# A change to a kernel

A Trainium2 kernel in Tile for eight cores. Each change is traced through the code before it is run; then its result is given, and at the end why.

## The inputs

From the reference program:

~~~python
D_MODEL = 4096
BATCH = 1
SEQ = 256
DEPTH = 1
N_META = 16
ATTN_HEADS = 16
HEAD_DIM = 128
D_ATTN = ATTN_HEADS * HEAD_DIM
D_CONV = D_MODEL - D_ATTN
CONV_GROUPS = 16
CONV_WIDTH = 3
D_MIX = D_ATTN + D_CONV
D_IN = 4 * D_ATTN + 4 * D_CONV
Q_BLOCK = 128
EPS = 1e-6
kernel_name = "hymba_stickbreak_shortconv_hybrid"
_drawn_inputs = setup_float32
def setup_float32(seed: int = 0) -> dict:
    key = jax.random.key(0)
    ks = jax.random.split(key, 10)
    f32 = jnp.float32
    x = jax.random.normal(ks[0], (BATCH, SEQ, D_MODEL), f32)
    meta_tokens = jax.random.normal(ks[1], (N_META, D_MODEL), f32)
    norm_g = 1.0 + 0.01 * jax.random.normal(ks[2], (DEPTH, D_MODEL), f32)
    w_in = jax.random.normal(ks[3], (DEPTH, D_MODEL, D_IN), f32) * (D_MODEL ** -0.5)
    conv_w = jax.random.normal(ks[4], (DEPTH, CONV_WIDTH, D_CONV), f32) * (CONV_WIDTH ** -0.5)
    attn_norm_g = 1.0 + 0.01 * jax.random.normal(ks[5], (DEPTH, D_ATTN), f32)
    conv_norm_g = 1.0 + 0.01 * jax.random.normal(ks[6], (DEPTH, D_CONV), f32)
    w_out = jax.random.normal(ks[7], (DEPTH, D_MIX, D_MODEL), f32) * (D_MIX ** -0.5)
    final_norm_g = 1.0 + 0.01 * jax.random.normal(ks[8], (D_MODEL,), f32)
    return {"x": x, "meta_tokens": meta_tokens, "norm_g": norm_g, "w_in": w_in,
            "conv_w": conv_w, "attn_norm_g": attn_norm_g, "conv_norm_g": conv_norm_g,
            "w_out": w_out, "final_norm_g": final_norm_g}
def setup_float32(seed=0):
    import zlib
    import numpy as np
    out = dict(_drawn_inputs(seed))
    spreads = {}
    factors = {'norm_g': 4.176, 'attn_norm_g': 8.0, 'conv_norm_g': 8.0, 'final_norm_g': 5.659}
    for name, (base, spread) in spreads.items():
        noise = np.random.default_rng([zlib.crc32(name.encode()), seed]).standard_normal(out[name].shape)
        drawn = base * np.exp(spread * noise) if base else spread * noise
        out[name] = __import__('jax').numpy.asarray(drawn.astype(out[name].dtype))
    for name, factor in factors.items():
        out[name] = (out[name] * factor).astype(out[name].dtype)
    return out
def setup_inputs():
    return {k: jnp.asarray(v).astype(jnp.bfloat16) for k, v in setup_float32(0).items()}
~~~

## The kernel

This version passes the check below.

~~~python
from concourse import bass, mybir, masks
F32 = mybir.dt.float32
BF16 = mybir.dt.bfloat16
ALU = mybir.AluOpType
ACTF = mybir.ActivationFunctionType
ENG = mybir.EngineType
P = 128
D = 4096
KT = D // P
NM = 16
SEQ = 256
NTOK = NM + SEQ
OC = 512
CUTS = (((0, 256), (256, 512)), ((0, 384), (384, 512)))
EPS = 1e-6
GROUPS = (8, 8, 8, 8)
def input_shard_spec():
    ax = ("core_a", "core_b", "hbm")
    return {
        "conv_w": (None, None, ax),
        "attn_norm_g": (None, ax),
        "conv_norm_g": (None, ax),
        "w_out": (None, None, ax),
        "final_norm_g": (ax,),
    }
def kernel(tc, ins, outs):
    nc = tc.nc
    x, meta, norm_g, w_in = ins["x"], ins["meta_tokens"], ins["norm_g"], ins["w_in"]
    conv_w, ang, cng = ins["conv_w"], ins["attn_norm_g"], ins["conv_norm_g"]
    w_out, fng = ins["w_out"], ins["final_norm_g"]
    out = outs[0]
    pid = nc.sync.partition_id()
    wo_view = w_out[0].rearrange("(j p) c -> p j c", p=P)
    grp = []
    k0 = 0
    for s in GROUPS:
        grp.append((k0, s, k0 * P))
        k0 += s
    with (
        tc.sbuf_pool(name="const", bufs=1) as cp,
        tc.sbuf_pool(name="wts", bufs=26) as wp,
        tc.sbuf_pool(name="work", bufs=1) as sp,
        tc.psum_pool(name="ps", bufs=1) as pp,
        tc.manual_schedule(engines={ENG.PE, ENG.SP}),
    ):
        B = [pp.tile([P, 512], F32, name=f"bank{i}") for i in range(8)]
        def tmp(shape, dtype, tag, bufs=2):
            return sp.tile(shape, dtype, name=tag, tag=tag, bufs=bufs)
        xs = sp.tile([P, 8, D // 4], BF16, name="xs", tag="xs")
        def load_x(g, a, eng):
            k0, s, base = grp[g]
            f0, nf = k0 * 32, 32 * s
            c0 = base + a * nf
            eng.dma_start(
                xs[32 * a:32 * a + 32, :, f0:f0 + nf],
                x[0, :, c0:c0 + nf].rearrange("(b i) f -> i b f", i=32),
            )
        gb = cp.tile([P, KT], BF16, name="gb")
        nc.gpsimd.dma_start(
            gb[:].rearrange("p (g s) -> p g s", s=8), norm_g[0].rearrange("(g p s) -> p g s", p=P, s=8))
        mt = sp.tile([NM, D], BF16, name="mt")
        nc.gpsimd.dma_start(mt[:], meta[:, :])
        for a in (2, 3):
            load_x(0, a, nc.scalar)
        nc.scalar.preload_act_table_set("natural_log_exp_and_others")
        wt = {}
        def load_w(kt, half):
            if (kt // 2, half) not in wt:
                wt[kt // 2, half] = wp.tile([P, 2, 4, 256], BF16, name="w", tag="w")
            for k0, s, base in grp:
                if k0 <= kt < k0 + s:
                    v = w_in[0, base:base + s * P, :].rearrange("(p s) (n c) -> p s n c", s=s, n=8)
                    nc.sync.dma_start(
                        wt[kt // 2, half][:, kt % 2],
                        v[:, kt - k0, 4 * half:4 * half + 4, bass.ds(pid * 256, 256)],
                    )
        def W(kt, half, sec, g):
            return wt[kt // 2, half][:, kt % 2, sec, g * P:(g + 1) * P]
        for a in (0, 1):
            load_x(0, a, nc.sync)
        for kt in range(KT):
            load_w(kt, 0)
            for g, kk0 in ((1, 2), (2, 8), (3, 14)):
                if kk0 <= kt < kk0 + 4:
                    load_x(g, kt - kk0, nc.sync)
        fg = cp.tile([P, OC], BF16, name="fg")
        nc.sync.dma_start(fg[:], fng[:].rearrange("(o c) -> o c", o=1).to_broadcast([P, OC]))
        for kt in range(KT):
            load_w(kt, 1)
        xres = [sp.tile([P, OC], BF16, name=f"xr{t}") for t in range(2)]
        for t in range(2):
            nc.sync.dma_start(xres[t][:], x[0, t * P:(t + 1) * P, bass.ds(pid * OC, OC)])
        wO = []
        for j in range(0, KT, 4):
            t = wp.tile([P, 4, OC], BF16, name="wo", tag="w")
            nc.sync.dma_start(t[:], wo_view[:, j:j + 4, :])
            wO.append(t)
        warm = cp.tile([P, 512], BF16, name="warm")
        nc.vector.memset(warm[:], 0.0)
        gT = cp.tile([P, KT], F32, name="gT")
        nc.vector.tensor_copy(gT[:], gb[:])
        vec = cp.tile([16, P], BF16, name="vec")
        nc.vector.memset(vec[:], 0.0)
        nc.gpsimd.dma_start(vec[0:6, :], conv_w[0].rearrange("w (g p) -> (w g) p", p=P))
        nc.gpsimd.dma_start(vec[6:8, :], ang[0].rearrange("(g p) -> g p", p=P))
        nc.gpsimd.dma_start(vec[8:10, :], cng[0].rearrange("(g p) -> g p", p=P))
        ident = cp.tile([P, P], BF16, name="ident")
        masks.make_identity(nc, ident[:])
        ones_m = cp.tile([P, P], BF16, name="ones_m")
        nc.gpsimd.memset(ones_m[:], 1.0)
        ones_f = cp.tile([P, P], F32, name="ones_f")
        nc.gpsimd.memset(ones_f[:], 1.0)
        mean_m = cp.tile([P, P], BF16, name="mean_m")
        nc.gpsimd.memset(mean_m[:], 1.0 / 128.0)
        su = cp.tile([P, P], BF16, name="su")
        nc.gpsimd.memset(su[:], 1.0)
        nc.gpsimd.affine_select(
            out=su[:], in_=su[:], compare_op=ALU.is_gt, fill=0.0, base=0,
            pattern=[[-1, P]], channel_multiplier=1,
        )
        mask = cp.tile([P, 416], BF16, name="mask")
        nc.gpsimd.memset(mask[:], 1.0)
        for c0, c1, q0, s0 in ((0, 256, 16, 0), (256, 400, 128, 128), (400, 416, 256, 256)):
            nc.gpsimd.affine_select(
                out=mask[:, c0:c1], in_=mask[:, c0:c1], compare_op=ALU.is_gt, fill=0.0,
                base=q0 - s0, pattern=[[1, c1 - c0]], channel_multiplier=-1,
            )
        delta = cp.tile([P, 32], F32, name="delta")
        nc.gpsimd.tensor_add(delta[:], ident[:, 0:32], ident[:, 32:64])
        nc.gpsimd.tensor_add(delta[:], delta[:], ident[:, 64:96])
        nc.gpsimd.tensor_add(delta[:], delta[:], ident[:, 96:128])
        epsc = cp.tile([P, 1], F32, name="epsc")
        nc.gpsimd.memset(epsc[:], EPS)
        def rsqrt(dst, src, scale):
            nc.scalar.activation(dst, src, ACTF.Ln, bias=epsc[:, 0:1], scale=scale)
            nc.scalar.activation(dst, dst, ACTF.Exp, scale=-0.5)
        xT = cp.tile([P, KT, NTOK], BF16, name="xT")
        raw = [sp.tile([P, SEQ], BF16, name=f"raw{i}") for i in range(3)]
        def make_xT(kt):
            for k0, s, base in grp:
                if k0 <= kt < k0 + s:
                    src = xs[:, :, k0 * 32:(k0 + s) * 32].rearrange("p b (j s) -> p s b j", s=s)[:, kt - k0]
            r = raw[kt % 3]
            nc.vector.transpose(r[:].rearrange("p (b i) -> p b i", i=32), src)
            nc.vector.tensor_scalar_mul(xT[:, kt, NM:], r[:], gT[:, kt:kt + 1])
        def meta_xT(pm, n0, n1):
            nc.vector.tensor_mul(
                xT[:, n0:n1, 0:NM], pm[:, n0 * NM:n1 * NM].rearrange("p (k i) -> p k i", i=NM),
                gT[:, n0:n1].rearrange("p (k o) -> p k o", o=1).to_broadcast([P, n1 - n0, NM]))
        def meta_mm(pm):
            for k0, s, base in grp:
                v = mt[:, base:base + s * P].rearrange("i (p s) -> i s p", s=s)
                for j in range(s):
                    c = (k0 + j) * NM
                    nc.tensor.matmul(pm[:, c:c + NM], v[:, j], ident[0:NM, 0:NM], start=c == 0, stop=c == (KT - 1) * NM)
        junk = sp.tile([P, OC], BF16, name="junk")
        ssq = cp.tile([P, 2, 8], F32, name="ssq")
        ssm = cp.tile([NM, 8], F32, name="ssm")
        def squares(hf):
            for b in range(8):
                nc.scalar.activation(
                    junk[:], xs[:, b, hf * 512:hf * 512 + 512], ACTF.Square, accum_out=ssq[:, hf, b:b + 1])
        def meta_squares():
            for b in range(8):
                nc.scalar.activation(
                    junk[0:NM, :], mt[:, b * 512:b * 512 + 512], ACTF.Square, accum_out=ssm[:, b:b + 1])
        rr = cp.tile([P, NTOK], F32, name="rr")
        rr2 = cp.tile([P, NTOK], F32, name="rr2")
        rrx = rr[:, NM:]
        dsq = sp.tile([P, NTOK], F32, name="dsq")
        nc.gpsimd.memset(dsq[:, 0:NM], 0.0)
        def input_rms():
            nc.vector.reduce_sum(ssm[:, 0:1], ssm[:], axis=mybir.AxisListType.X)
            nc.vector.tensor_scalar_mul(dsq[0:NM, 0:NM], ident[0:NM, 0:NM], ssm[:, 0:1])
            nc.vector.tensor_add(ssq[:, 0, :], ssq[:, 0, :], ssq[:, 1, :])
            nc.vector.tensor_mul(
                dsq[:, NM:].rearrange("p (b i) -> p b i", i=32),
                delta[:].rearrange("p (o i) -> p o i", o=1).to_broadcast([P, 8, 32]),
                ssq[:, 0, :].rearrange("p (b o) -> p b o", o=1).to_broadcast([P, 8, 32]))
            pr = B[7]
            nc.tensor.matmul(pr[:, 0:NTOK], ones_f[:], dsq[:], start=True, stop=True)
            rsqrt(rr[:], pr[:, 0:NTOK], 1.0 / D)
            nc.vector.tensor_mul(rr2[:], rr[:], rr[:])
        vcol = cp.tile([P, 16], F32, name="vcol")
        qq, gg, kk, vv = B[0], B[1], B[2:4], B[4:6]
        for _ in range(10):
            nc.tensor.matmul(B[6][:], warm[:, 0:P], warm[:], start=True, stop=True)
        meta_mm(B[7])
        meta_xT(B[7], 0, 8)
        for kt in range(KT):
            make_xT(kt)
            if kt == 3:
                meta_xT(B[7], 8, KT)
                meta_squares()
            if kt == 12:
                squares(0)
            if kt == 24:
                squares(1)
            st, sto = kt == 0, kt == KT - 1
            for h in range(2):
                hs = slice(h * 256, (h + 1) * 256)
                nc.tensor.matmul(qq[:, hs], W(kt, 0, 0, h), xT[:, kt, NM:], start=st and h == 0, stop=sto and h == 1)
                nc.tensor.matmul(gg[:, hs], W(kt, 0, 3, h), xT[:, kt, NM:], start=st and h == 0, stop=sto and h == 1)
                nc.tensor.matmul(kk[h][:, 0:NTOK], W(kt, 0, 1, h), xT[:, kt, :], start=st, stop=sto)
                nc.tensor.matmul(vv[h][:, 0:NTOK], W(kt, 0, 2, h), xT[:, kt, :], start=st, stop=sto)
            if kt == 20:
                nc.tensor.transpose(B[6][:, 0:8].bitcast(BF16), vec[:], ident[0:16, 0:16])
                nc.scalar.copy(vcol[:], B[6][:, 0:8].bitcast(BF16))
            if kt == 29:
                input_rms()
        every_a = cp.tile([P, 8, 2, SEQ], BF16, name="every_a")
        every_c = [cp.tile([P, 8, SEQ], BF16, name=f"every_c{g}") for g in range(2)]
        sizes = [(c1 - c0) // 2 + 1 for cut in CUTS for c0, c1 in cut]
        gath = sp.tile([P, 8 * sum(sizes)], F32, name="gath", tag="xs")
        gv, o = [], 0
        for n in sizes:
            gv.append(gath[:, o:o + 8 * n].rearrange("p (r c) -> p r c", r=8))
            o += 8 * n
        def silu(dst, src):
            a = tmp([P, SEQ], F32, "sa")
            nc.vector.tensor_scalar_max(a[:], src, -80.0)
            nc.scalar.activation(a[:], a[:], ACTF.Exp, scale=-1.0)
            nc.scalar.activation(a[:], a[:], ACTF.Ln, bias=1.0)
            nc.scalar.activation(a[:], a[:], ACTF.Exp, scale=-1.0)
            nc.vector.tensor_mul(dst, src, a[:])
        def norm_sq(y):
            sq = tmp([P, SEQ], BF16, "sq")
            nc.scalar.activation(sq[:], y, ACTF.Square)
            return sq
        def norm_apply(y, sq, gcol, dst, pm):
            nc.tensor.matmul(pm[:, 0:SEQ], mean_m[:], sq[:], start=True, stop=True)
            r = tmp([P, SEQ], F32, "gr")
            rsqrt(r[:], pm[:, 0:SEQ], 1.0)
            nc.vector.scalar_tensor_tensor(dst, y, gcol, r[:], ALU.mult, ALU.mult)
        mixa = sp.tile([P, 2, SEQ], BF16, name="mixa")
        st_ = [dict(), dict()]
        TB = (B[5], B[1])
        def evac():
            for h in range(2):
                s = st_[h]
                s["q"] = sp.tile([P, SEQ], BF16, name=f"q{h}")
                nc.vector.scalar_tensor_tensor(s["q"][:], qq[:, h * 256:(h + 1) * 256], P ** -0.5, rrx, ALU.mult, ALU.mult)
            for h in range(2):
                s = st_[h]
                s["k"] = sp.tile([P, 384], BF16, name=f"k{h}")
                nc.gpsimd.memset(s["k"][:, NTOK:], 0.0)
                nc.vector.tensor_mul(s["k"][:, 0:NTOK], kk[h][:, 0:NTOK], rr[:])
                s["vT"] = sp.tile([P, 384], BF16, name=f"vT{h}")
                nc.gpsimd.memset(s["vT"][:, NTOK:], 0.0)
                nc.vector.tensor_mul(s["vT"][:, 0:NTOK], vv[h][:, 0:NTOK], rr[:])
            for h in range(2):
                s = st_[h]
                s["g"] = sp.tile([P, SEQ], F32, name=f"g{h}")
                nc.vector.tensor_mul(s["g"][:], gg[:, h * 256:(h + 1) * 256], rrx)
        def stage0(h):
            s = st_[h]
            pz = TB[h]
            for i, (c0, c1, t0) in enumerate(((0, 256, 0), (256, 400, 112), (400, 416, 240))):
                nc.tensor.matmul(pz[:, c0:c1], s["k"][:, i * P:(i + 1) * P], s["q"][:, t0:], start=True, stop=True)
            z = pz[:, 0:416]
            az = tmp([P, 416], F32, "az")
            nc.scalar.activation(az[:], z, ACTF.Abs)
            nc.scalar.activation(az[:], az[:], ACTF.Exp, scale=-1.0)
            nc.scalar.activation(az[:], az[:], ACTF.Ln, bias=1.0)
            spm = tmp([P, 416], F32, "spm", 1)
            nc.vector.scalar_tensor_tensor(spm[:], z, 0.0, az[:], ALU.max, ALU.add)
            s["lb"] = tmp([P, 416], F32, "lb")
            nc.vector.scalar_tensor_tensor(s["lb"][:], z, 0.0, az[:], ALU.min, ALU.subtract)
            s["spb"] = tmp([P, 416], BF16, "spb")
            nc.vector.tensor_mul(s["spb"][:], spm[:], mask[:])
        def stage_v(h):
            s = st_[h]
            pvt = TB[h][:, 0:192].bitcast(BF16)
            s["v"] = sp.tile([P, 3, P], BF16, name=f"v{h}")
            for i in range(3):
                nc.tensor.transpose(pvt[:, i * P:(i + 1) * P], s["vT"][:, i * P:(i + 1) * P], ident[:])
            nc.scalar.copy(s["v"][:].rearrange("p i d -> p (i d)"), pvt)
        def stage1(h):
            s = st_[h]
            spb = s["spb"]
            pc = TB[h]
            nc.tensor.matmul(pc[:, 0:256], su[:], spb[:, 0:256], start=True, stop=False)
            nc.tensor.matmul(pc[:, 112:256], ones_m[:], spb[:, 256:400], start=False, stop=False)
            nc.tensor.matmul(pc[:, 240:256], ones_m[:], spb[:, 400:416], start=False, stop=True)
            nc.tensor.matmul(pc[:, 256:400], su[:], spb[:, 256:400], start=True, stop=False)
            nc.tensor.matmul(pc[:, 384:400], ones_m[:], spb[:, 400:416], start=False, stop=True)
            nc.tensor.matmul(pc[:, 400:416], su[:], spb[:, 400:416], start=True, stop=True)
            lb = s["lb"]
            nc.vector.tensor_sub(lb[:], lb[:], pc[:, 0:416])
            nc.scalar.activation(lb[:], lb[:], ACTF.Exp)
            s["a"] = tmp([P, 416], BF16, "a")
            nc.vector.tensor_mul(s["a"][:], lb[:], mask[:])
        def stage2(h):
            s = st_[h]
            a, v = s["a"], s["v"]
            po = TB[h]
            nc.tensor.matmul(po[:, 0:256], v[:, 0, :], a[:, 0:256], start=True, stop=False)
            nc.tensor.matmul(po[:, 112:256], v[:, 1, :], a[:, 256:400], start=False, stop=False)
            nc.tensor.matmul(po[:, 240:256], v[:, 2, :], a[:, 400:416], start=False, stop=True)
            silu(s["g"][:], s["g"][:])
            s["y"] = s["g"]
            nc.vector.tensor_mul(s["y"][:], po[:, 0:SEQ], s["g"][:])
            s["sq"] = norm_sq(s["y"][:])
        def stage3(h):
            s = st_[h]
            norm_apply(s["y"][:], s["sq"], vcol[:, 6 + h:7 + h], mixa[:, h, :], TB[h])
        cst = [dict(), dict()]
        cst[0].update(c=B[6], h=B[7], bz=B[0])
        cst[1].update(c=B[2], h=B[4], bz=B[3])
        def conv_mm(g, kt, which):
            s = cst[g]
            st, sto = kt == 0, kt == KT - 1
            for n in which:
                if n == "c":
                    nc.tensor.matmul(s["c"][:, 0:258], W(kt, 1, 1, g), xT[:, kt, NM - 2:], start=st, stop=sto)
                elif n == "h":
                    nc.tensor.matmul(s["h"][:, 0:258], W(kt, 1, 2, g), xT[:, kt, NM - 2:], start=st, stop=sto)
                elif n == "z":
                    nc.tensor.matmul(s["bz"][:, 256:512], W(kt, 1, 3, g), xT[:, kt, NM:], start=st, stop=False, skip_group_check=True)
                else:
                    nc.tensor.matmul(s["bz"][:, 0:256], W(kt, 1, 0, g), xT[:, kt, NM:], start=False, stop=sto, skip_group_check=True)
        def conv_z(g):
            s = cst[g]
            s["sz"] = sp.tile([P, SEQ], F32, name=f"sz{g}")
            nc.vector.tensor_mul(s["sz"][:], s["bz"][:, 256:512], rrx)
            silu(s["sz"][:], s["sz"][:])
            nc.vector.tensor_mul(s["sz"][:], s["sz"][:], rrx)
        def conv_u(g):
            s = cst[g]
            u = tmp([P, 258], F32, "u", 1)
            nc.vector.tensor_mul(u[:], s["c"][:, 0:258], rr2[:, NM - 2:])
            nc.vector.tensor_mul(u[:], u[:], s["h"][:, 0:258])
            y = sp.tile([P, SEQ], F32, name=f"yc{g}")
            s["y"] = y
            for tap in range(3):
                wcol = vcol[:, 2 * tap + g:2 * tap + g + 1]
                if tap == 0:
                    nc.vector.tensor_scalar_mul(y[:], u[:, 0:256], wcol)
                else:
                    nc.vector.scalar_tensor_tensor(y[:], u[:, tap:tap + 256], wcol, y[:], ALU.mult, ALU.add)
            nc.vector.tensor_mul(y[:], y[:], s["sz"][:])
        def conv_b(g):
            s = cst[g]
            nc.vector.tensor_mul(s["y"][:], s["y"][:], s["bz"][:, 0:256])
            s["sq"] = norm_sq(s["y"][:])
        def conv_norm(g):
            s = cst[g]
            s["mix"] = sp.tile([P, SEQ], BF16, name=f"mixc{g}")
            norm_apply(s["y"][:], s["sq"], vcol[:, 8 + g:9 + g], s["mix"][:], TB[g])
        with tc.collective(
            replica_groups=[list(range(8))],
            shared_outs=[every_a[:], every_c[0][:], every_c[1][:], gath[:]],
            sems=7,
        ) as cc:
            def gather_mix(dst, src, sem):
                cc.remote_dma_broadcast_einops(dst, src, remote_sem=cc.sems[sem], repeat="R p f -> S p R f")
            evac()
            for kt in range(4):
                conv_mm(0, kt, "ch")
            for kt in range(4):
                conv_mm(0, kt, "zb")
            for kt in range(4):
                conv_mm(1, kt, "chzb")
            hooks = {
                4: [lambda: stage_v(0)], 5: [lambda: stage_v(1), lambda: stage0(0)], 6: [lambda: stage0(1)],
                9: [lambda: stage1(0)], 10: [lambda: stage1(1)],
                13: [lambda: stage2(0)], 14: [lambda: stage2(1)],
            }
            for kt in range(4, 16):
                conv_mm(0, kt, "chzb")
                conv_mm(1, kt, "chzb")
                for f in hooks.get(kt, ()):
                    f()
            for kt in range(16, 32):
                conv_mm(0, kt, "chzb")
                if kt == 20:
                    stage3(0)
                if kt == 23:
                    stage3(1)
                    gather_mix(
                        every_a[:].rearrange("p r h t -> p r (h t)"), mixa[:].rearrange("p h t -> p (h t)"), 0)
                    cc.wait_inc(cc.sems[0], 16, acquire=[every_a[:]])
            conv_z(0)
            conv_u(0)
            conv_b(0)
            for kt in range(16, 32):
                conv_mm(1, kt, "z")
            conv_z(1)
            for n in "ch":
                for kt in range(16, 32):
                    conv_mm(1, kt, n)
            conv_norm(0)
            gather_mix(every_c[0][:], cst[0]["mix"][:], 1)
            cc.wait_inc(cc.sems[1], 16, acquire=[every_c[0][:]])
            conv_u(1)
            for kt in range(16, 32):
                conv_mm(1, kt, "b")
            conv_b(1)
            kts = [("a", i) for i in range(16)] + [(0, r) for r in range(8)] + [(1, r) for r in range(8)]
            def out_mm(dst, t, piece, cols, first, last):
                part, i = piece
                ts = slice(t * P, (t + 1) * P)
                if part == "a":
                    lhs, row = every_a[:, i // 2, i % 2, ts], i
                else:
                    lhs, row = every_c[part][:, i, ts], 16 + 2 * i + part
                nc.tensor.matmul(dst, lhs, wO[row // 4][:, row % 4, cols], start=first, stop=last)
            def resid(dst, t, cols):
                nc.tensor.matmul(dst, ident[:], xres[t][:, cols], start=True, stop=False)
            def send(po, t, hf):
                c0, c1 = CUTS[t][hf]
                n, dst, sem = c1 - c0, gv[2 * t + hf], 3 + 2 * t + hf
                snd = sp.tile([P, n // 2 + 1], F32, name=f"snd{sem}")
                nc.vector.tensor_mul(snd[:, 0:n // 2].bitcast(BF16), po, fg[:, c0:c1])
                nc.scalar.activation(junk[:, 0:n], po, ACTF.Square, accum_out=snd[:, n // 2:])
                cc.remote_dma_broadcast_einops(dst, snd[:], remote_sem=cc.sems[sem], repeat="R p f -> S p R f")
                cc.wait_inc(cc.sems[sem], 16, acquire=[dst])
            def ssq_sum(t, hf):
                c0, c1 = CUTS[t][hf]
                r = sp.tile([P, 1], F32, name=f"tot{t}{hf}")
                nc.vector.reduce_sum(
                    r[:], gv[2 * t + hf][:, :, (c1 - c0) // 2:].rearrange("p r o -> p (r o)"), axis=mybir.AxisListType.X)
                if hf == 0:
                    nc.vector.tensor_scalar(r[:], r[:], 1.0 / D, EPS, ALU.mult, ALU.add)
                return r
            def total_scale(tot):
                nc.scalar.activation(tot[1][:], tot[1][:], ACTF.Ln, bias=tot[0][:, 0:1], scale=1.0 / D)
                nc.scalar.activation(tot[1][:], tot[1][:], ACTF.Exp, scale=-0.5)
                return tot[1]
            def finish(t, scl, chunks):
                ov = out[0, t * P:(t + 1) * P, :].rearrange("p (r c) -> p r c", c=OC)
                r = 0
                for step in chunks:
                    fin = wp.tile([P, step, OC], BF16, name="fin", tag="w")
                    for hf, (c0, c1) in enumerate(CUTS[t]):
                        src = gv[2 * t + hf][:, r:r + step, 0:(c1 - c0) // 2].bitcast(BF16)
                        if hf == 0:
                            nc.vector.tensor_scalar_mul(fin[:, :, c0:c1], src, scl[:, 0:1])
                        else:
                            nc.scalar.mul(fin[:, :, c0:c1], src, scl[:, 0:1])
                    nc.sync.dma_start(ov[:, r:r + step, :], fin[:])
                    r += step
            for hf, (c0, c1) in enumerate(CUTS[0]):
                po = B[6 + hf][:, 0:c1 - c0]
                resid(po, 0, slice(c0, c1))
                for i, pc in enumerate(kts):
                    out_mm(po, 0, pc, slice(c0, c1), False, i == 31)
                    if i == 11 and hf == 0:
                        conv_norm(1)
                        gather_mix(every_c[1][:], cst[1]["mix"][:], 2)
                        cc.wait_inc(cc.sems[2], 16, acquire=[every_c[1][:]])
                send(po, 0, hf)
            with tc.manual_schedule(engines={ENG.PE, ENG.SP, ENG.DVE, ENG.Activation}):
                tot = [ssq_sum(0, hf) for hf in range(2)]
                scl = total_scale(tot)
                finish(0, scl, (2, 2, 2, 2))
                for hf, (c0, c1) in enumerate(CUTS[1]):
                    po = B[2 * hf][:, 0:c1 - c0]
                    resid(po, 1, slice(c0, c1))
                    for i, pc in enumerate(kts):
                        out_mm(po, 1, pc, slice(c0, c1), False, i == 31)
                    send(po, 1, hf)
                tot = [ssq_sum(1, hf) for hf in range(2)]
                scl = total_scale(tot)
                finish(1, scl, (1, 1, 2, 2, 2))
~~~

## The check

Each version is built for the chip and then run in the instruction-level simulator with its race detector on. The run must end, and the outputs must be finite and agree with the reference within bounds. A version can fail by a data race, a semaphore race, a deadlock, NaN or inf, wrong values, a read of memory that it has not written, or a refusal by the build. The simulator fills memory that was never written with NaN and refuses most reads of bytes that still belong to an earlier tile. Tile gives a tile its slot at its first write; tiles of one tag take their slots in the order in which the code first writes them, while other ready work may be reordered; a deadlock over slots is found when the kernel is built. The race detector takes semaphore waits and drains, with what follows from them, as order. Queue order serves between TensorE's matmuls and transposes, except in the row-tile case below; on another engine it does not order a compute instruction's write after an earlier compute instruction's read, whatever the distance. It also counts as data races, when nothing orders them, two engines on one PSUM bank and 32-partition quadrant, reads included; two matmuls from different row tiles of one tiling mode into one bank and quadrant; and two Pool instructions in which different Q7 cores both read or both write the same 16 partitions, the cores being counted from each operand's start partition. A wait on an engine's compute instruction covers its earlier compute instructions. Most reads of SBUF or PSUM bytes last written under another tensor's name are refused, padding included.

## Change 1, to the kernel above

~~~diff
--- before.py
+++ after.py
@@ -63,6 +63,8 @@
         for a in (2, 3):
             load_x(0, a, nc.scalar)
         nc.scalar.preload_act_table_set("natural_log_exp_and_others")
+        vec = cp.tile([16, P], BF16, name="vec")
+        nc.gpsimd.memset(vec[:], 0.0)
         wt = {}
         def load_w(kt, half):
             if (kt // 2, half) not in wt:
@@ -83,6 +85,9 @@
             for g, kk0 in ((1, 2), (2, 8), (3, 14)):
                 if kk0 <= kt < kk0 + 4:
                     load_x(g, kt - kk0, nc.sync)
+        nc.sync.dma_start(vec[0:6, :], conv_w[0].rearrange("w (g p) -> (w g) p", p=P))
+        nc.sync.dma_start(vec[6:8, :], ang[0].rearrange("(g p) -> g p", p=P))
+        nc.sync.dma_start(vec[8:10, :], cng[0].rearrange("(g p) -> g p", p=P))
         fg = cp.tile([P, OC], BF16, name="fg")
         nc.sync.dma_start(fg[:], fng[:].rearrange("(o c) -> o c", o=1).to_broadcast([P, OC]))
         for kt in range(KT):
@@ -99,11 +104,6 @@
         nc.vector.memset(warm[:], 0.0)
         gT = cp.tile([P, KT], F32, name="gT")
         nc.vector.tensor_copy(gT[:], gb[:])
-        vec = cp.tile([16, P], BF16, name="vec")
-        nc.vector.memset(vec[:], 0.0)
-        nc.gpsimd.dma_start(vec[0:6, :], conv_w[0].rearrange("w (g p) -> (w g) p", p=P))
-        nc.gpsimd.dma_start(vec[6:8, :], ang[0].rearrange("(g p) -> g p", p=P))
-        nc.gpsimd.dma_start(vec[8:10, :], cng[0].rearrange("(g p) -> g p", p=P))
         ident = cp.tile([P, P], BF16, name="ident")
         masks.make_identity(nc, ident[:])
         ones_m = cp.tile([P, P], BF16, name="ones_m")
@@ -136,23 +136,25 @@
             nc.scalar.activation(dst, dst, ACTF.Exp, scale=-0.5)
         xT = cp.tile([P, KT, NTOK], BF16, name="xT")
         raw = [sp.tile([P, SEQ], BF16, name=f"raw{i}") for i in range(3)]
-        def make_xT(kt):
+        def turn_x(kt):
             for k0, s, base in grp:
                 if k0 <= kt < k0 + s:
                     src = xs[:, :, k0 * 32:(k0 + s) * 32].rearrange("p b (j s) -> p s b j", s=s)[:, kt - k0]
-            r = raw[kt % 3]
-            nc.vector.transpose(r[:].rearrange("p (b i) -> p b i", i=32), src)
-            nc.vector.tensor_scalar_mul(xT[:, kt, NM:], r[:], gT[:, kt:kt + 1])
+            nc.vector.transpose(raw[kt % 3][:].rearrange("p (b i) -> p b i", i=32), src)
+        def scale_x(kt):
+            nc.vector.tensor_scalar_mul(xT[:, kt, NM:], raw[kt % 3][:], gT[:, kt:kt + 1])
         def meta_xT(pm, n0, n1):
             nc.vector.tensor_mul(
                 xT[:, n0:n1, 0:NM], pm[:, n0 * NM:n1 * NM].rearrange("p (k i) -> p k i", i=NM),
                 gT[:, n0:n1].rearrange("p (k o) -> p k o", o=1).to_broadcast([P, n1 - n0, NM]))
-        def meta_mm(pm):
-            for k0, s, base in grp:
+        def meta_mm(pm, g0, g1):
+            for k0, s, base in grp[g0:g1]:
                 v = mt[:, base:base + s * P].rearrange("i (p s) -> i s p", s=s)
                 for j in range(s):
                     c = (k0 + j) * NM
-                    nc.tensor.matmul(pm[:, c:c + NM], v[:, j], ident[0:NM, 0:NM], start=c == 0, stop=c == (KT - 1) * NM)
+                    nc.tensor.matmul(
+                        pm[:, c:c + NM], v[:, j], ident[0:NM, 0:NM], start=c == 0, stop=c == (KT - 1) * NM,
+                        skip_group_check=True)
         junk = sp.tile([P, OC], BF16, name="junk")
         ssq = cp.tile([P, 2, 8], F32, name="ssq")
         ssm = cp.tile([NM, 8], F32, name="ssm")
@@ -183,31 +185,38 @@
             nc.vector.tensor_mul(rr2[:], rr[:], rr[:])
         vcol = cp.tile([P, 16], F32, name="vcol")
         qq, gg, kk, vv = B[0], B[1], B[2:4], B[4:6]
-        for _ in range(10):
-            nc.tensor.matmul(B[6][:], warm[:, 0:P], warm[:], start=True, stop=True)
-        meta_mm(B[7])
-        meta_xT(B[7], 0, 8)
-        for kt in range(KT):
-            make_xT(kt)
-            if kt == 3:
-                meta_xT(B[7], 8, KT)
-                meta_squares()
-            if kt == 12:
-                squares(0)
-            if kt == 24:
-                squares(1)
-            st, sto = kt == 0, kt == KT - 1
-            for h in range(2):
-                hs = slice(h * 256, (h + 1) * 256)
-                nc.tensor.matmul(qq[:, hs], W(kt, 0, 0, h), xT[:, kt, NM:], start=st and h == 0, stop=sto and h == 1)
-                nc.tensor.matmul(gg[:, hs], W(kt, 0, 3, h), xT[:, kt, NM:], start=st and h == 0, stop=sto and h == 1)
-                nc.tensor.matmul(kk[h][:, 0:NTOK], W(kt, 0, 1, h), xT[:, kt, :], start=st, stop=sto)
-                nc.tensor.matmul(vv[h][:, 0:NTOK], W(kt, 0, 2, h), xT[:, kt, :], start=st, stop=sto)
-            if kt == 20:
-                nc.tensor.transpose(B[6][:, 0:8].bitcast(BF16), vec[:], ident[0:16, 0:16])
-                nc.scalar.copy(vcol[:], B[6][:, 0:8].bitcast(BF16))
-            if kt == 29:
-                input_rms()
+        with tc.manual_schedule(engines={ENG.PE, ENG.SP, ENG.DVE}):
+            for _ in range(9):
+                nc.tensor.matmul(B[6][:], warm[:, 0:P], warm[:], start=True, stop=True)
+            meta_mm(B[7], 0, 1)
+            turn_x(0)
+            for kt in range(KT):
+                if kt + 1 < KT:
+                    turn_x(kt + 1)
+                scale_x(kt)
+                if kt == 0:
+                    meta_xT(B[7], 0, 8)
+                if kt == 4:
+                    meta_xT(B[7], 8, KT)
+                    meta_squares()
+                if kt == 16:
+                    squares(0)
+                if kt == 25:
+                    squares(1)
+                st, sto = kt == 0, kt == KT - 1
+                for h in range(2):
+                    hs = slice(h * 256, (h + 1) * 256)
+                    nc.tensor.matmul(qq[:, hs], W(kt, 0, 0, h), xT[:, kt, NM:], start=st and h == 0, stop=sto and h == 1)
+                    nc.tensor.matmul(gg[:, hs], W(kt, 0, 3, h), xT[:, kt, NM:], start=st and h == 0, stop=sto and h == 1)
+                    nc.tensor.matmul(kk[h][:, 0:NTOK], W(kt, 0, 1, h), xT[:, kt, :], start=st, stop=sto)
+                    nc.tensor.matmul(vv[h][:, 0:NTOK], W(kt, 0, 2, h), xT[:, kt, :], start=st, stop=sto)
+                if kt == 1:
+                    meta_mm(B[7], 1, 4)
+                if kt == 28:
+                    nc.tensor.transpose(B[6][:, 0:8].bitcast(BF16), vec[:], ident[0:16, 0:16])
+                    nc.scalar.copy(vcol[:], B[6][:, 0:8].bitcast(BF16))
+                if kt == 30:
+                    input_rms()
         every_a = cp.tile([P, 8, 2, SEQ], BF16, name="every_a")
         every_c = [cp.tile([P, 8, SEQ], BF16, name=f"every_c{g}") for g in range(2)]
         sizes = [(c1 - c0) // 2 + 1 for cut in CUTS for c0, c1 in cut]
@@ -373,7 +382,7 @@
                     f()
             for kt in range(16, 32):
                 conv_mm(0, kt, "chzb")
-                if kt == 20:
+                if kt == 28:
                     stage3(0)
                 if kt == 23:
                     stage3(1)
@@ -440,16 +449,19 @@
                             nc.scalar.mul(fin[:, :, c0:c1], src, scl[:, 0:1])
                     nc.sync.dma_start(ov[:, r:r + step, :], fin[:])
                     r += step
-            for hf, (c0, c1) in enumerate(CUTS[0]):
-                po = B[6 + hf][:, 0:c1 - c0]
-                resid(po, 0, slice(c0, c1))
-                for i, pc in enumerate(kts):
-                    out_mm(po, 0, pc, slice(c0, c1), False, i == 31)
-                    if i == 11 and hf == 0:
-                        conv_norm(1)
-                        gather_mix(every_c[1][:], cst[1]["mix"][:], 2)
-                        cc.wait_inc(cc.sems[2], 16, acquire=[every_c[1][:]])
-                send(po, 0, hf)
+            for lo, hi in ((0, 24), (24, 32)):
+                for hf, (c0, c1) in enumerate(CUTS[0]):
+                    po = B[6 + hf][:, 0:c1 - c0]
+                    if lo == 0:
+                        resid(po, 0, slice(c0, c1))
+                    for i in range(lo, hi):
+                        out_mm(po, 0, kts[i], slice(c0, c1), False, i == 31)
+                        if i == 11 and hf == 0:
+                            conv_norm(1)
+                            gather_mix(every_c[1][:], cst[1]["mix"][:], 2)
+                            cc.wait_inc(cc.sems[2], 16, acquire=[every_c[1][:]])
+                    if hi == 32:
+                        send(po, 0, hf)
             with tc.manual_schedule(engines={ENG.PE, ENG.SP, ENG.DVE, ENG.Activation}):
                 tot = [ssq_sum(0, hf) for hf in range(2)]
                 scl = total_scale(tot)
~~~

### Trace

1. The hunks, in order.
- `vec` is created earlier, and its memset moves from `nc.vector` to `nc.gpsimd`.
- The three DMAs into `vec` (rows 0-5, 6-7, 8-9) move from the Pool queue to `nc.sync`, after the half-0 weights.
- The old `vec` block is removed.
- `make_xT` splits into `turn_x` (writes `raw[kt % 3]`) and `scale_x` (reads it, writes `xT`). `meta_mm` gains `g0, g1` and `skip_group_check=True`.
- The main loop goes under a manual schedule that adds DVE. Warm matmuls go from 10 to 9, `meta_mm` is issued in two parts into bank 7, `squares` moves to kt 16 and 25, the `vec` transpose into bank 6 to kt 28, and `input_rms` to kt 30.
- `stage3(0)` moves from kt 20 to kt 28; it touches bank 5 and `mixa[:, 0, :]`.
- The t=0 output loop is split into pieces 0..23 and 24..31 over banks 6 and 7, with `send` in the second pass.

2. `vec`. Is every transposed byte written first? `nc.gpsimd.memset(vec[:], 0.0)` covers 16 x 128 in SBUF, which is legal for Pool. The DMAs then overwrite rows 0-9, and rows 10-15 stay zero. Tile orders the overlapping writes and the later read. Does the SP position create a cycle? The DMAs come after 16 half-0 weight tiles, which fit in 26 slots, and for their data wait only on the Pool memset. The half-1 tiles, numbers 17 to 32, need slots back from tile 27 on, but those are queued after `vec`. The transpose at kt 28 therefore does not depend on them. Closed.

3. `turn_x`/`scale_x`. Before the loop `turn_x(0)` writes raw 0. At kt=0, `turn_x(1)` writes raw 1 and `scale_x(0)` reads raw 0. At kt=1, `turn_x(2)` writes raw 2 and raw 1 is read. At kt=2, `turn_x(3)` overwrites raw 0, which was read at kt=0. At kt=31 no turn is issued and `scale_x(31)` reads raw 1, written by `turn_x(31)` at kt=30. The write after an earlier DVE read needs a wait, which Tile's dependency tracking supplies. The contents are right for every kt.

4. Meta columns. Question: are the bits of bank 7 right when the meta matmuls are split? `meta_mm(B[7], 0, 1)` writes columns 0..127, with `start` only at c == 0. That clears the bits of the bank over all four quadrants, since M is 128. `meta_mm(B[7], 1, 4)` at kt=1 writes columns 128..511 without start. Nothing else wrote those columns since the clear, so the Trainium skill's PSUM page gives an overwrite. No other matmul targets bank 7 until `pr` at kt=30.
`meta_xT(B[7], 0, 8)` is issued at kt=0 ahead of that trip's matmuls, which read `xT[:, 0, :]`. `meta_xT(B[7], 8, KT)` is issued at kt=4, after the second part, and the first use is kt=8. PE and DVE share bank 7 in time order: Tile serializes same-bank accesses of two engines. Closed.

5. Does the fixed DVE order deadlock with PE? At kt=30 DVE has `turn_x(31)`, `scale_x(30)`, then `input_rms`. Its first four DVE operations need `ssm` and `ssq`, from Activation squares issued at kt 4, 16 and 25. PE reaches the `pr` matmul after kt=30's products, all of whose `xT` is already scaled. Activation then gives `rr`, and DVE writes `rr2`, then `scale_x(31)`. PE's kt=31 waits for that. No edge runs backwards.
`squares(0)` reads `xs` columns 0..511 (groups 0, 1) and `squares(1)` 512..1023 (groups 2, 3). All `xs` loads are queued on SP during half-0 loading or on the scalar queue before it. Closed.

6. Transpose at kt=28: bank 6 was last used by the warm matmuls, and conv begins using it after the loop. `vcol` is written before stage3 and conv read it. Closed.

7. `stage3(0)` at kt 28. The lines in the `range(16, 32)` loop now read `if kt == 28: stage3(0)` followed by `if kt == 23: stage3(1)` and `gather_mix(every_a[:]..., mixa[:].rearrange("p h t -> p (h t)"), 0)`.
By hand: kt=16..22 issue only `conv_mm(0, kt, "chzb")`. At kt=23, `stage3(1)` writes `mixa[:, 1, :]`, columns 256..511, through `norm_apply(..., mixa[:, h, :], TB[h])`. The gather then reads all 512 columns. At kt=28, `stage3(0)` writes columns 0..255.
Question: does anything else write `mixa[:, 0, :]` before kt=23? `mixa` is made with `sp.tile([P, 2, SEQ], BF16, name="mixa")` and there is no memset. Its only writer is `norm_apply` called from `stage3`. `stage2(0)` at kt=14 ends at `s["sq"]` and does not touch `mixa`.

8. Could scheduling put `stage3(0)`'s write ahead of the gather? Dependencies are taken in code order: the gather's read precedes the write, so the write is a write after a read and is held behind the gather. The PE order is also fixed, and `stage3(0)`'s mean matmul sits after the kt=28 products. There is no data edge from the later write to the earlier read, so no schedule fills columns 0..255 in time.

9. What lies in those bytes? `mixa` has its own tag in a pool with one buffer, and shares it with no tile (the shared "xs" tag is `xs` and `gath`). They are therefore never-written memory, filled with NaN. The broadcast sends 128 x 256 such bf16 values to every core, into h=0 of `every_a`. `out_mm` uses `every_a[:, i // 2, i % 2, ts]` for even i, so every output column would also go NaN if the run went on. The first event is the DMA's read of unwritten bytes.

10. Other effects of the delay. Bank 5 is not used by conv group 0 or 1 (banks 6, 7, 0 and 2, 4, 3), so holding `po` there is harmless. The "sq" tag has two slots: h0, h1, then the conv ones after kt=28, so no slot cycle forms.

11. Output split. Pass (0, 24): bank 6 gets the residual and pieces 0..23, with `conv_norm(1)` and the third gather at i == 11; bank 7 gets the same pieces. Pass (24, 32) adds `every_c[1]` pieces, stopping at i == 31, then sends with semaphores 3 and 4. Each bank holds one group, started by one residual matmul. All 32 pieces enter once per bank. Closed.

12. Weighing. Every other move keeps writers ahead of readers. Step 7 is certain on every schedule: the attention gather at kt=23 reads half of `mixa` before its only writer at kt=28. The forecast is a failure as a read of memory never written; the NaN in the outputs is its consequence.

Verdict before the run: it reads memory that it has not written, or goes out of bounds (chance of passing: 2 in 100).

### Result

The version read memory that it had not written, or went out of bounds.

~~~text
concourse.bass_interp.WorkerFailure: Worker process crashed during simulation: 5 (exit code 1), 7 (exit code 1)
Worker 5 raised RuntimeError: Attempt to read data for sbuf tensor mixa_708 (id: 78) accessed memory that's partially uninitialized
(The other workers' errors are in this exception's `raised`, and on stderr.)
~~~

## Why change 1 failed

Another version passed the same check. Against the failing version:

~~~diff
--- before.py
+++ after.py
@@ -382,7 +382,7 @@
                     f()
             for kt in range(16, 32):
                 conv_mm(0, kt, "chzb")
-                if kt == 28:
+                if kt == 20:
                     stage3(0)
                 if kt == 23:
                     stage3(1)
~~~

The fault is the new position of `stage3(0)`. `mixa = sp.tile([P, 2, SEQ], BF16, name="mixa")` has no memset, and its only writer is `norm_apply(..., mixa[:, h, :], TB[h])` inside `stage3`. With `if kt == 28: stage3(0)`, the trip kt=23 comes first: `stage3(1)` writes `mixa[:, 1, :]`, columns 256 to 511, and `gather_mix` then reads all 512 columns. Columns 0 to 255 have never been written.

Tile takes dependencies in code order, so the later write is a write after the gather's read and cannot feed it. Workers 5 and 7 crashed, and worker 5's message names `mixa_708` as "partially uninitialized", which fits one written half out of two.

The deciding rule is the check's: most reads of unwritten memory are refused, and the broadcast's read of `mixa` is one of them. The order comes from the code.

The repair line `if kt == 20:` puts both writes before the gather again. It cures the fault rather than silencing the check.

A chip would be harmed too (not run): the broadcast would send whatever SBUF held in that half to every core. `out_mm` uses it for every even `i` of the "a" pieces, and the later `stage3(0)` result would never be sent.

The trace in hindsight. The forecast was right. Step 7 decided it, with the hand run of kt=16 to 28 and the search for another writer of `mixa[:, 0, :]`; step 8 rightly excluded a reordering.

Step 7 is false in "`stage2(0)` at kt=14": `hooks` runs `stage2(0)` at kt=13 and `stage2(1)` at kt=14. Neither touches `mixa`, so the conclusion stands. Step 5's account of the `xs` loads leaves out that group 0's loads for `a` 0 and 1 are queued on SP just before the half-0 weights, which changes nothing.

Step 10 is false in "Bank 5 is not used by conv group 0 or 1": `conv_norm(0)` passes `TB[0]`, which is `B[5]`, to `norm_apply`. That call comes after the loop, and so after `stage3(0)`, so the delay is still harmless there.

The pass of the near version settles, for the simulator, the doubts over `vec`, the DVE order, the split meta matmuls and the split output loop.

To carry over. When a stage that fills one slice of a tile is moved to another loop trip, find the first read of the whole tile, here the broadcast source, and compare its trip with the last writer's.
